# A change to a kernel

A Trainium2 kernel in Tile. Each change is traced through the code before it is run; then its result is given, and at the end why.

## The inputs

From the reference program:

~~~python
D_MODEL = 1024
BATCH = 1
SEQ = 1024
DEPTH = 1
LRU_HEADS = 16
LRU_HEAD_DIM = 64
D_LRU = LRU_HEADS * LRU_HEAD_DIM
SC_GROUPS = 8
SC_GROUP_DIM = 64
D_SC = SC_GROUPS * SC_GROUP_DIM
D_MIX = D_LRU + D_SC
D_IN = 2 * D_LRU + 3 * D_SC
LRU_CONV_WIDTH = 4
SC_CONV_WIDTH = 3
RG_C = 8.0
D_FF = 3 * D_MODEL
FFN_CONV_WIDTH = 3
EPS = 1e-6
MLA_HEADS = 4
QK_NOPE_DIM = 128
QK_ROPE_DIM = 64
QK_DIM = QK_NOPE_DIM + QK_ROPE_DIM
V_HEAD_DIM = 128
Q_LORA_RANK = 512
KV_LORA_RANK = 256
MLA_WIDTH = MLA_HEADS * V_HEAD_DIM
ROPE_THETA = 10000.0
Q_BLOCK = 128
POOL_WINDOWS = (2, 4, 8, 16)
POOL_GROUPS = len(POOL_WINDOWS)
POOL_WIDTH = D_MODEL - MLA_WIDTH
POOL_GROUP_DIM = POOL_WIDTH // POOL_GROUPS
MIX_WIDTH = MLA_WIDTH + POOL_WIDTH
IN_SPLITS = (Q_LORA_RANK, KV_LORA_RANK, QK_ROPE_DIM, MLA_WIDTH, POOL_WIDTH, POOL_WIDTH)
IN_WIDTH = sum(IN_SPLITS)
RMS_EPS = 1e-6
LN_EPS = 1e-5
_drawn_inputs = setup_inputs
def setup_inputs(seed=0):
    out = dict(first_inputs(seed))
    for name, value in second_inputs(seed + 1).items():
        if name != "x":
            out[name + "_2"] = value
    return out
def setup_inputs(seed=0):
    import zlib
    import numpy as np
    out = dict(_drawn_inputs(seed))
    spreads = {}
    factors = {'norm1_g': 3.446,
     'lru_ba': 8.0,
     'lru_bx': 8.0,
     'norm2_g': 5.073,
     'final_g': 2.819,
     'q_norm_g_2': 8.0,
     'kv_norm_g_2': 8.0,
     'pool_scale_2': 3.38,
     'ln_b_2': 2.869}
    for name, (base, spread) in spreads.items():
        noise = np.random.default_rng([zlib.crc32(name.encode()), seed]).standard_normal(out[name].shape)
        drawn = base * np.exp(spread * noise) if base else spread * noise
        out[name] = __import__('jax').numpy.asarray(drawn.astype(out[name].dtype))
    for name, factor in factors.items():
        out[name] = (out[name] * factor).astype(out[name].dtype)
    return out
~~~

## The kernel

This version passes the check below. Parts that the changes do not touch are left out, as marked.

~~~python
import math
from contextlib import ExitStack
import numpy as np
import concourse.bass as bass
import concourse.tile as tile
from concourse import mybir
from concourse._compat import with_exitstack
F32 = mybir.dt.float32
F32R = mybir.dt.float32r
BF16 = mybir.dt.bfloat16
I32 = mybir.dt.int32
AF = mybir.ActivationFunctionType
ALU = mybir.AluOpType
ADD, SUB, MUL, MAX = ALU.add, ALU.subtract, ALU.mult, ALU.max
PSUM = bass.MemoryType.PSUM
DRAM = bass.MemoryType.DRAM
P = 128
S = 1024
D = 1024
NT = 8
NU = 35
LEAD = 3
WARM = 18
RMS_EPS = 1e-6
LN_EPS = 1e-5
RG_C = 8.0
ALPHA = 2.0 ** 0.25
QK_SCALE = 192.0 ** -0.5
N_CST = 160
def shape_constants():
    c = np.zeros((P, N_CST), np.float32)
    c[:, 0:P] = np.eye(P, dtype=np.float32)
    f = (np.float64(10000.0) ** (-(np.arange(32) / 32))).astype(np.float32)
    c[:, P] = np.tile(f, 4)
    c[:, 130:146] = 1.0 / np.arange(1, 17, dtype=np.float32)
    return c
def turn_parts(e):
    x = (2.0 ** e / (2 * math.pi)) % 1.0
    parts = []
    for s in (12, 24, 36):
        q = round(x * 2.0 ** s) / 2.0 ** s
        parts.append(q)
        x -= q
    return parts
@with_exitstack
def kernel_body(ctx: ExitStack, tc: tile.TileContext, I, out):
    nc = tc.nc
    V, A, G, PE, SY = nc.vector, nc.scalar, nc.gpsimd, nc.tensor, nc.sync
    up = ctx.enter_context(tc.tile_pool(name="up", bufs=1))
    cp = ctx.enter_context(tc.tile_pool(name="cp", bufs=1))
    pp = ctx.enter_context(tc.tile_pool(name="pp", bufs=1, space=PSUM))
    dp = ctx.enter_context(tc.tile_pool(name="dp", bufs=1, space=DRAM))
    count = [0]
    def U(nm, dt=F32, shape=(P, 1024)):
        count[0] += 1
        return up.tile(list(shape), dt, name=f"{nm}_{count[0]}", tag="U", bufs=NU)
    def HT(nm, dt=F32R):
        count[0] += 1
        return up.tile([P, 8, 512], dt, name=f"{nm}_{count[0]}", tag="H", bufs=4)
    def PS(nm):
        count[0] += 1
        return pp.tile([P, 1024], F32, name=f"{nm}_{count[0]}", tag="ps", bufs=4)
    def small(nm, w, bufs=1, dt=F32):
        count[0] += 1
        return cp.tile([P, w], dt, name=f"{nm}_{count[0]}", tag=nm, bufs=bufs)
    def f(ap):
        return ap.bitcast(F32)
    def split(src, nm, shape=(P, 1024), E=V):
        hi = U(nm + "h", F32R, shape)
        lo = U(nm + "l", F32R, shape)
        A.copy(hi, src)
        E.tensor_tensor(lo, src, f(hi), SUB)
        return hi, lo
    def products(ps, terms, first=True, last=True):
        n = len(terms)
        for j, (l, r) in enumerate(terms):
            PE.matmul(ps, lhsT=l, rhs=r, start=(first and j == 0), stop=(last and j == n - 1))
    def three(l, r, li, ri):
        return [(l[0][li], r[0][ri]), (l[0][li], r[1][ri]), (l[1][li], r[0][ri])]
    cst = cp.tile([P, N_CST], F32, name="cst")
    ident = cst[:, 0:P]
    freq = cst[:, P:P + 1]
    ones = cp.tile([P, P], F32, name="ones")
    ones_r = cp.tile([P, P], F32R, name="ones_r")
    eps = cp.tile([P, 4], F32, name="eps")
    vec = cp.tile([P, 96], F32, name="vec")
    fvec = cp.tile([P, 144], F32, name="fvec")
    sp8 = cp.tile([P, 8], F32, name="sp8")
    nsp8 = cp.tile([P, 8], F32, name="nsp8")
    X = []
    for t in range(NT):
        X.append(U(f"x{t}"))
    def g_bcast(ap, nm):
        t = U(nm)
        SY.dma_start(t, ap.partition_broadcast(P))
        return t
# ... lines 97 to 104 left out
    def vec_load():
        r_lru = I["lru_conv_w"][0].rearrange("j (c p) -> (j c) p", p=P)
        SY.dma_start(rows[0:32, 0, :], r_lru)
        for j, nm in enumerate(("lru_conv_b", "lru_ba", "lru_bx", "lru_lambda")):
            dst, src = rows[32 + 8 * j:40 + 8 * j, 0, :], I[nm][0].rearrange("(c p) -> c p", p=P)
            if nm == "lru_bx":
                SY.dma_start(dst[:, 0:64], src[:, 64:128])
                SY.dma_start(dst[:, 64:128], src[:, 0:64])
            else:
                SY.dma_start(dst, src)
        SY.dma_start(rows[64:76, 0, :], I["sc_conv_w"][0].rearrange("j (c p) -> (j c) p", p=P))
        SY.dma_start(rows[76:80, 0, :], I["q_norm_g_2"].rearrange("(c p) -> c p", p=P))
# ... lines 117 to 121 left out
    def vec_setup():
        ps = PS("vecps")
# ... lines 124 to 131 left out
        V.tensor_scalar(t[0], lam, -1.0, None, MUL)
        V.tensor_tensor(t[1], lam, t[0], MAX)
        A.activation(t[2], t[1], AF.Exp, scale=-1.0)
        V.tensor_scalar(t[1], t[2], 2.0, None, ADD)
# ... lines 136 to 142 left out
        V.tensor_scalar(t[4], t[4], 2.0, None, MUL)
        V.scalar_tensor_tensor(t[4], t[0], 0.0, t[4], MAX, ADD)
        V.tensor_scalar(sp8, t[4], RG_C, None, MUL)
        V.tensor_scalar(nsp8, t[4], -RG_C, None, MUL)
    def lw(j, c):
        k = j * 8 + c
        return vec[:, k:k + 1]
    def vcol(k):
        return vec[:, k:k + 1]
    def fw(j, fi):
        k = j * 48 + fi
        return fvec[:, k:k + 1]
    due = {}
    step = [0]
    def post(delay, fn, front=False):
        due.setdefault(step[0] + delay, []).append(fn)
        if front:
            fronts.append(fn)
    soon, fronts = [], []
    def post_soon(fn):
        if soon:
            soon[-1].insert(0, fn)
        else:
            post(1, fn)
    class Chunk:
        def __init__(self, load, cut, body):
            self.load, self.cut, self.body = load, cut, body
    def w_cols(ap, c0, nm):
        st = {}
        def load():
            st["raw"] = U(nm, F32, (P, 8, P))
            SY.dma_start(st["raw"], ap[:, c0:c0 + P].rearrange("(k p) c -> p k c", p=P))
        def cut():
            st["w"] = split(st.pop("raw"), nm, (P, 8, P))
        return st, load, cut
    def w_rows(ap, r0s, nm):
        st = {}
        def load():
            st["raw"] = []
            for r0 in r0s:
                t = U(nm)
                SY.dma_start(t, ap[r0:r0 + P, :])
                st["raw"].append(t)
        def cut():
            st["w"] = [split(t, nm) for t in st.pop("raw")]
        return st, load, cut
    H = [[None, None], [None, None]]
    def mm_cols(ps, w, n, k0=0, k1=8, c0=0, c1=512):
        terms = []
        for k in range(k0, k1):
            terms += three(w, (H[0][n], H[1][n]), (slice(None), k, slice(None)), (slice(None), k, slice(c0, c1)))
        products(ps[:, n * 512 + c0:n * 512 + c1], terms, k0 == 0, k1 == 8)
    def col_chunk(ap, c0, nm, after, load=None):
        st, ld, cut = w_cols(ap, c0, nm)
        if load is not None:
            ld = lambda: load(st)
        def body(items):
            for it in items:
                it()
            ps = PS(nm)
            mm_cols(ps, st["w"], 0)
            mm_cols(ps, st["w"], 1)
            after(ps)
        ch = Chunk(ld, cut, body)
        ch.st, ch.after, ch.nm = st, after, nm
        return ch
    def mm_rows(ps, y, w, t, halves=(0, 1)):
        terms = [[], []]
        for n in halves:
            li = (slice(None), slice(t * P, (t + 1) * P))
            ri = (slice(None), slice(n * 512, (n + 1) * 512))
            for e in range(len(y)):
                terms[n] += three(y[e], w[e], li, ri)
            products(ps[:, n * 512:(n + 1) * 512], terms[n])
    def add_x(t, ps):
        V.tensor_tensor(X[t], X[t], ps, ADD)
    def row_chunk(ap, r0s, nm, get_y, take):
        st, ld, cut = w_rows(ap, r0s, nm)
        def body(items):
            y = get_y()
            todo = sorted(items, key=lambda it: it not in fronts)
            soon.append(todo)
            for t in range(NT):
                ps = PS(nm)
                mm_rows(ps, y, st["w"], t)
# ... lines 228 to 234 left out
        ch.st, ch.get_y, ch.nm = st, get_y, nm
        return ch
    def rsqrt_col(v, out, tmp):
        A.activation(tmp[:, 0:1], v, AF.Sqrt)
        newton(v, out, tmp)
    def newton(v, out, tmp):
        V.reciprocal(out, tmp[:, 0:1])
        V.tensor_tensor(tmp[:, 1:2], out, v, MUL)
        V.scalar_tensor_tensor(tmp[:, 1:2], tmp[:, 1:2], -0.5, out, MUL, MUL)
        V.scalar_tensor_tensor(out, tmp[:, 1:2], 1.5, out, ADD, MUL)
    class Norm:
        def __init__(self, gB, inplace):
            self.gB, self.inplace, self.st = gB, inplace, {}
            for a in range(2):
                for n in range(2):
                    H[a][n] = HT(f"H{a}{n}")
        def a(self, t):
            xn = U("xn")
            ss = small("ss", 4, 4)
            self.st[t] = (xn, ss)
            A.activation(xn, X[t], AF.Square, accum_out=ss[:, 0:1])
            root = A.activation(ss[:, 1:2], ss[:, 0:1], AF.Sqrt, scale=1.0 / D, bias=eps[:, 0:1])
            V.reciprocal(ss[:, 2:3], ss[:, 1:2])
            return root
        def b(self, t):
            self.b1(t, G)
            self.b2(t)
        def b1(self, t, N):
            ss = self.st[t][1]
            inv, tmp, v = ss[:, 2:3], ss[:, 3:4], ss[:, 0:1]
            N.tensor_scalar(v, v, 1.0 / D, RMS_EPS, MUL, ADD)
            N.tensor_tensor(tmp, inv, v, MUL)
            N.tensor_tensor(tmp, tmp, inv, MUL)
            N.tensor_scalar(tmp, tmp, -0.5, 1.5, MUL, ADD)
            N.tensor_tensor(inv, tmp, inv, MUL)
        def b2(self, t):
            xn, ss = self.st[t]
            dst = X[t] if self.inplace else xn
            V.scalar_tensor_tensor(dst, X[t], ss[:, 2:3], self.gB, MUL, MUL)
            self.st[t] = dst
        def T(self, t):
            self.T1(t)
            self.T2(t)
        def T1(self, t):
            src = self.st[t]
            ps = self.st[t] = PS("T")
            for k in range(8):
                PE.transpose(ps[:, k * P:(k + 1) * P], src[:, k * P:(k + 1) * P], ident)
        def T2(self, t):
            v = self.st.pop(t).rearrange("p (k t) -> p k t", k=8)
            sl = (slice(None), slice(None), slice((t % 4) * P, (t % 4 + 1) * P))
            A.copy(H[0][t // 4][sl], v)
            V.tensor_tensor(H[1][t // 4][sl], v, f(H[0][t // 4][sl]), SUB)
    def transition(tile_t, norm, first, second):
        for t in range(NT):
            tile_t(t)
            norm.a(t)
# ... lines 292 to 308 left out
    def joined(row, gname, inplace, first, second):
        g = {}
        def load():
            row.load()
            first.load()
            second.load()
            g["B"] = g_bcast(gname, "gB")
        def cut():
            row.cut()
            first.cut()
            second.cut()
        def body(items):
            todo = list(items)
            for it in todo:
                it()
            y = row.get_y()
            def tile_t(t):
                ps = PS(row.nm)
                mm_rows(ps, y, row.st["w"], t)
                add_x(t, ps)
            transition(tile_t, Norm(g["B"], inplace), first, second)
# ... lines 330 to 332 left out
    Y = {}
    xc_t, ge_t, gwt = {}, {}, {}
    LOW, HIGH = slice(0, 64), slice(64, 128)
    def gate_weights_load():
        t = gwt["raw"] = U("gates", F32, (P, 8, P))
        for nm, cols in (("lru_wa", (LOW, HIGH)), ("lru_wx", (HIGH, LOW))):
            w = I[nm][0].rearrange("(c two) i j -> two i c j", two=2)
            for rows_, half, col in zip((LOW, HIGH), (0, 1), cols):
                SY.dma_start(t[rows_, :, col], w[half])
    def stacked(src, rows_, nm, shape, twice):
        other = HIGH if rows_ == LOW else LOW
        hi = U(nm + "h", F32R, shape)
        lo = U(nm + "l", F32R, shape) if twice else hi
        A.copy(hi[rows_], src[rows_])
        V.tensor_tensor(lo[other], src[rows_], f(hi[rows_]), SUB)
        if not twice:
            return hi
        A.copy(hi[other], src[rows_])
        V.tensor_tensor(lo[rows_], src[rows_], f(hi[rows_]), SUB)
        return hi, lo
    def gate_weights_cut():
        t = gwt.pop("raw")
        gwt["w"] = [stacked(t, r, "gates", (P, 8, P), True) for r in (LOW, HIGH)]
    def lru_conv(c, ps):
        xc = U("xc")
        A.activation(xc, ps, AF.Identity, bias=vcol(32 + c), scale=lw(3, c))
        for j in range(1, 4):
            V.scalar_tensor_tensor(xc[:, j:], ps[:, :S - j], lw(3 - j, c), xc[:, j:], MUL, ADD)
        xc_t[c] = xc, [stacked(xc, r, "xc", (P, 1024), False) for r in (LOW, HIGH)]
    def lru_gates(c):
        xc, xs = xc_t[c]
        pa, pb = PS("pa"), PS("pb")
        for ps, w, x in zip((pa, pb), gwt["w"], xs):
            for n in range(2):
                ns = slice(n * 512, (n + 1) * 512)
                products(ps[:, ns], [(part[:, c, :], x[:, ns]) for part in w])
        xc_t[c] = xc
        post_soon(lambda: lru_1(c, pa, pb))
    def lru_1(c, pa, pb):
        r, i = U("r"), U("i")
        A.activation(r[LOW], pa[LOW], AF.Sigmoid, bias=vcol(40 + c)[LOW])
        A.activation(i[LOW], pa[HIGH], AF.Sigmoid, bias=vcol(48 + c)[HIGH])
        A.activation(r[HIGH], pb[HIGH], AF.Sigmoid, bias=vcol(40 + c)[HIGH])
        A.activation(i[HIGH], pb[LOW], AF.Sigmoid, bias=vcol(48 + c)[LOW])
        a, b = U("a"), U("b")
        A.activation(b, r, AF.Tanh, scale=sp8[:, c:c + 1])
# ... lines 379 to 383 left out
    def lru_2(c, a, b, i):
        A.activation(b, b, AF.Sqrt)
        V.tensor_tensor(b, b, i, MUL)
        V.tensor_tensor_scan(i, a, b, 0.0, MUL, ADD)
        G.tensor_tensor(i, i, ge_t.pop(c), MUL)
        Y[c] = split(i, f"y{c}")
    def x_chunk(c):
        def after(ps):
            post(1, lambda: lru_conv(c, ps), True)
            post(3, lambda: lru_gates(c))
        return col_chunk(w_in, c * P, f"wx{c}", after)
    def g_chunk(c):
        def gelu(ps):
            ge = U("ge")
            A.activation(ge, ps, AF.Gelu_apprx_tanh)
            ge_t[c] = ge
        return col_chunk(w_in, 1024 + c * P, f"wg{c}", lambda ps: post(1, lambda: gelu(ps)))
    sc_t = {}
    def sc_c_chunk(c):
        def ev(ps):
            t = U("scc")
            A.copy(t, ps)
            sc_t[c] = t
        return col_chunk(w_in, 2560 + c * P, f"wc{c}", lambda ps: post(1, lambda: ev(ps)))
    def sc_x_chunk(c):
        def ev(ps):
            v = sc_t[c]
            V.tensor_tensor(v, v, ps, MUL)
            o = U("sco")
            A.activation(o, v, AF.Copy, scale=vcol(64 + 2 * 4 + c))
            for j in range(1, 3):
                V.scalar_tensor_tensor(o[:, j:], v[:, :S - j], vcol(64 + (2 - j) * 4 + c), o[:, j:], MUL, ADD)
            sc_t[c] = o
        return col_chunk(w_in, 3072 + c * P, f"ws{c}", lambda ps: post(1, lambda: ev(ps)))
    def sc_b_chunk(c):
        def ev(ps):
            o = sc_t.pop(c)
            V.tensor_tensor(o, o, ps, MUL)
            Y[8 + c] = split(o, f"y{8 + c}")
        return col_chunk(w_in, 2048 + c * P, f"wb{c}", lambda ps: post(1, lambda: ev(ps)))
    def o_chunk(j):
        return row_chunk(w_out, [2 * j * P, (2 * j + 1) * P], f"wo{j}",
                         lambda: [Y.pop(2 * j), Y.pop(2 * j + 1)], add_x)
    w_up = I["w_up"][0]
    w_down = I["w_down"][0]
    NF = 24
    ff_t, GY = {}, {}
    def ff_chunk(fi, up_half):
        base = NF if up_half else 0
        def conv(ps):
            o = U("ffc")
            A.activation(o, ps, AF.Copy, scale=fw(2, base + fi))
            for j in range(1, 3):
                V.scalar_tensor_tensor(o[:, j:], ps[:, :S - j], fw(2 - j, base + fi), o[:, j:], MUL, ADD)
            if not up_half:
                A.activation(o, o, AF.Gelu_apprx_tanh)
                ff_t[fi] = o
            else:
                g = ff_t.pop(fi)
                V.tensor_tensor(o, o, g, MUL)
                GY[fi] = split(o, f"gy{fi}")
        return col_chunk(w_up, (base + fi) * P, f"wf{base + fi}", lambda ps: post(1, lambda: conv(ps)))
    def d_chunk(j):
        return row_chunk(w_down, [2 * j * P, (2 * j + 1) * P], f"wd{j}",
                         lambda: [GY.pop(2 * j), GY.pop(2 * j + 1)], add_x)
# ... lines 449 to 451 left out
    def start_load():
        def x_load(t):
            SY.dma_start(X[t], I["x"][0, t * P:(t + 1) * P, :])
# ... lines 455 to 460 left out
        g0.load()
        for t in range(4, NT):
            x_load(t)
        vec_load()
        gate_weights_load()
    def start_body(items):
        with tc.manual_schedule():
            warm = PS("warm")
            for _ in range(WARM):
                PE.matmul(warm[:, 0:P], lhsT=ones, rhs=ones, start=True, stop=True)
            norm = Norm(start_t["g"], False)
            pa, pb = PS(x0.nm), PS(g0.nm)
            for t in range(2):
# ... lines 474 to 523 left out
    chunks.append(Chunk(start_load, lambda: None, start_body))
    order = "X1 G1 C0 X2 X3 G3 G2 S0 X4 G4 B0 O0 C1 X5 G5 S1 X6 G6 B1 O1 X7 G7 C2 O2 S2 B2 O3 O4 C3 S3 B3"
    kinds = {"X": x_chunk, "G": g_chunk, "C": sc_c_chunk, "S": sc_x_chunk, "B": sc_b_chunk, "O": o_chunk}
    for w in order.split():
        chunks.append(kinds[w[0]](int(w[1:])))
    chunks.append(joined(o_chunk(5), I["norm2_g"][0, :], False, ff_chunk(0, False), ff_chunk(0, True)))
    for fi in range(1, NF):
        chunks.append(ff_chunk(fi, False))
        chunks.append(ff_chunk(fi, True))
        if fi >= 2 and fi % 2 == 0 and fi < NF - 2:
            chunks.append(d_chunk(fi // 2 - 1))
    chunks.append(d_chunk(NF // 2 - 2))
# ... lines 536 to 539 left out
    R_d = [dp.tile([P, D], F32, name=f"R{t}") for t in range(NT)]
    def pool_weights():
        t = U("pw", F32, (P, 4, P))
        SY.dma_start(t, I["pool_w_2"].rearrange("g c d -> c g d"))
        post(2, lambda: pw_t.update(w=split(t, "pw", (P, 4, P))))
    def u_chunk(g):
        def ev(ps):
            u, s = U("u"), U("us")
            A.copy(u, ps)
            src, w = u, 1
            o = s
            for lvl in range(g + 1):
                A.copy(o[:, 0:w], src[:, 0:w])
                V.tensor_tensor(o[:, w:], src[:, w:], src[:, :S - w], ADD)
                w *= 2
                if lvl < g:
                    src, o = o, (U("us2") if lvl == 0 else src)
                    if o is u:
                        raise AssertionError
            V.tensor_tensor(o[:, 0:w], o[:, 0:w], cst[:, 130:130 + w], MUL)
            V.tensor_scalar(o[:, w:], o[:, w:], 1.0 / w, None, MUL)
            V.tensor_tensor(o, o, u, SUB)
            PL[g] = split(o, "pool")
        return col_chunk(w_in2, 1344 + g * P, f"wu{g}", lambda ps: post(1, lambda: ev(ps)))
    def gb_chunk(g):
        def ev(ps):
            t = U("sgb")
            A.activation(t, ps, AF.Silu)
            pl_t[g] = t
        def mix():
            ps = PS("pm")
            cx = (slice(None), g, slice(None))
            pl = PL.pop(g)
            for n in range(2):
                ri = (slice(None), slice(n * 512, (n + 1) * 512))
                products(ps[:, n * 512:(n + 1) * 512], three(pw_t["w"], pl, cx, ri))
            post(1, lambda: fin(ps))
        def fin(ps):
            t = pl_t.pop(g)
            V.scalar_tensor_tensor(t, ps, vcol(82 + g), t, MUL, MUL)
            YB[g] = split(t, f"yb{g}")
        def after(ps):
            post(1, lambda: ev(ps))
            post(2, mix)
        return col_chunk(w_in2, 1856 + g * P, f"wgb{g}", after)
    def ob_chunk(j):
        def take(t, ps):
            if j == 0:
                V.scalar_tensor_tensor(X[t], X[t], ALPHA, ps, MUL, ADD)
            else:
                add_x(t, ps)
                G.dma_start(R_d[t], X[t])
                if t == NT - 1:
                    X.clear()
        return row_chunk(w_out2, [512 + 2 * j * P, 512 + (2 * j + 1) * P], f"wob{j}",
                         lambda: [YB.pop(2 * j), YB.pop(2 * j + 1)], take)
    rot = {}
    def angles():
        pos = I["positions_2"]
        pi = U("posi", I32, (P, 256))
        for q in range(4):
            SY.dma_start(pi[32 * q:32 * q + 32, :], pos[0, q * 256:(q + 1) * 256].partition_broadcast(32))
        w = U("angw", F32, (P, 4, 256))
        w2 = U("angw2", F32, (P, 4, 256))
        post(1, lambda: angles_2(pi, w, w2))
    def angles_2(pi, w, w2):
        ang, c, n, acc = (w[:, j, :] for j in range(4))
        q1, q2, fin, _ = (w2[:, j, :] for j in range(4))
        MAGIC = 1.5 * 2.0 ** 23
        V.tensor_copy(ang, pi)
        V.tensor_scalar(ang, ang, freq, None, MUL)
        first = True
        for e in (19, 7, -5):
            m = MAGIC * 2.0 ** e
# ... lines 614 to 616 left out
            V.tensor_scalar(n, c, 2.0 ** -e, None, MUL)
            ka, kb, kc = turn_parts(e)
            V.tensor_scalar(q1, n, ka, None, MUL)
            V.tensor_scalar(q2, q1, MAGIC, None, ADD)
            V.tensor_scalar(q2, q2, MAGIC, None, SUB)
            V.tensor_tensor(q1, q1, q2, SUB)
            V.scalar_tensor_tensor(q1, n, kb, q1, MUL, ADD)
            V.scalar_tensor_tensor(q1, n, kc, q1, MUL, ADD)
            if first:
                V.tensor_copy(acc, q1)
            else:
                V.tensor_tensor(acc, acc, q1, ADD)
            first = False
        V.scalar_tensor_tensor(acc, ang, 1.0 / (2 * math.pi), acc, MUL, ADD)
        V.tensor_scalar(q2, acc, MAGIC, None, ADD)
# ... lines 632 to 637 left out
        TP = 2 * math.pi * (1 - 2.0 ** -22)
# ... lines 639 to 641 left out
        cd = dp.tile([32, S], F32, name="cos_d")
        sd = dp.tile([32, S], F32, name="sin_d")
        nd = dp.tile([32, S], F32, name="nsin_d")
        for q in range(4):
            sl = slice(32 * q, 32 * q + 32)
            G.dma_start(cd[:, q * 256:(q + 1) * 256], c[sl, :])
            G.dma_start(sd[:, q * 256:(q + 1) * 256], q1[sl, :])
            G.dma_start(nd[:, q * 256:(q + 1) * 256], fin[sl, :])
        def reload():
            C, Sg = U("cosT"), U("sinT")
            for b in range(4):
                SY.dma_start(C[32 * b:32 * b + 32, :], cd)
                SY.dma_start(Sg[32 * b:32 * b + 32, :], nd if b % 2 == 0 else sd)
            rot["C"], rot["S"] = C, Sg
        post(1, reload)
    def rotate(ps, nm):
        a, b = U(nm + "a"), U(nm + "b")
        A.copy(a, ps)
        for r in range(4):
            o = r ^ 1
            G.dma_start(b[32 * r:32 * r + 32, :], a[32 * o:32 * o + 32, :])
        return a, b
    def rotate_2(a, b):
        V.tensor_tensor(a, a, rot["C"], MUL)
        V.tensor_tensor(b, b, rot["S"], MUL)
        V.tensor_tensor(a, a, b, ADD)
        return a
    LQ, LKV, KR, GA = {}, {}, {}, {}
    GA_d = [dp.tile([P, S], F32, name=f"GA{h}") for h in range(4)]
    def low_chunk(store, j, c0, nm, last):
        def ev(ps):
            t = U(nm)
            A.copy(t, ps)
            store[j] = t
            if last is not None:
                last()
        return col_chunk(w_in2, c0, f"{nm}{j}", lambda ps: post(1, lambda: ev(ps)))
    def low_norm(store, n, gk, width, nm):
        acc = U("lsq")
        A.activation(acc, store[0], AF.Square)
        for j in range(1, n):
            sq = U("lsq")
            A.activation(sq, store[j], AF.Square)
            V.tensor_tensor(acc, acc, sq, ADD)
        parts = split(acc, nm)
        def sums():
            ps = PS("lss")
            for h in range(2):
                hs = slice(h * 512, (h + 1) * 512)
                products(ps[:, hs], [(ones_r, x[:, hs]) for x in parts])
            post(1, lambda: fin(ps))
        def fin(ps):
            v, s, y = acc, U("lsd"), U("linv")
            V.tensor_scalar(v, ps, 1.0 / width, RMS_EPS, MUL, ADD)
            A.activation(s, v, AF.Ln, scale=2.0 ** -40)
            A.activation(y, s, AF.Exp, scale=-0.5, bias=eps[:, 3:4])
            V.tensor_tensor(s, y, v, MUL)
            V.scalar_tensor_tensor(s, s, -0.5, y, MUL, MUL)
            V.scalar_tensor_tensor(y, s, 1.5, y, ADD, MUL)
            for j in range(n):
                t = store[j]
                V.scalar_tensor_tensor(t, t, vcol(gk + j), y, MUL, MUL)
                store[j] = split(t, nm)
        post(1, sums)
    def kr_chunk():
        def load(st):
            raw = U("wkr", F32, (P, 8, P))
            src = w_in2[:, 768:832].rearrange("(k p) c -> p k c", p=P)
            SY.dma_start(raw[:, :, 0:64], src)
            SY.dma_start(raw[:, :, 64:128], src)
            st["raw"] = raw
        def ev(ps):
            a, b = rotate(ps, "kr")
            def fin():
                KR["w"] = split(rotate_2(a, b), "kk")
            post(1, fin)
        return col_chunk(w_in2, 768, "wkr", lambda ps: post(1, lambda: ev(ps)), load=load)
    def ga_chunk(h):
        def ev(ps):
            t = U(f"ga{h}")
            A.activation(t, ps, AF.Silu)
            G.dma_start(GA_d[h], t)
        return col_chunk(w_in2, 832 + h * P, f"wga{h}", lambda ps: post(1, lambda: ev(ps)))
    hooks = {}
    hooks[id(chunks[-8])] = [angles]
    chunks.append(joined(last_d, I["final_g"], True, u_chunk(0), gb_chunk(0)))
    hooks[id(chunks[-1])] = [pool_weights]
    def xq_chunk(j):
        return low_chunk(LQ, j, j * P, "xq", (lambda: low_norm(LQ, 4, 76, 512.0, "lq")) if j == 3 else None)
    def xkv_chunk(j):
        return low_chunk(LKV, j, 512 + j * P, "xkv",
                         (lambda: low_norm(LKV, 2, 80, 256.0, "lkv")) if j == 1 else None)
    QN, QT, KN, WQ, VV = {}, {}, {}, {}, []
    w_uq = I["w_uq_2"].rearrange("(k p) c -> p k c", p=P)
    w_ukv = I["w_ukv_2"]
    def q_rope_chunk(p):
        st = {}
        def load():
            raw = U("wqr", F32, (P, 4, P))
            for j in range(2):
                c0 = (2 * p + j) * 192 + 128
                SY.dma_start(raw[:, :, 64 * j:64 * j + 64], w_uq[:, :, c0:c0 + 64])
            st["raw"] = raw
        def cut():
            st["w"] = split(st.pop("raw"), "wqr", (P, 4, P))
        def body(items):
            for it in items:
                it()
            ps = PS("qr")
            for n in range(2):
                terms = []
                for k in range(4):
                    terms += three(st["w"], LQ[k], (slice(None), k), (slice(None), slice(n * 512, (n + 1) * 512)))
                products(ps[:, n * 512:(n + 1) * 512], terms)
            a, b = rotate(ps, "qr")
            post(1, lambda: q_rope_fin(a, b, p))
        return Chunk(load, cut, body)
    def q_rope_fin(a, b, p):
        hi, lo = split(rotate_2(a, b), "qr")
        G.dma_start(b[0:64, :], f(hi)[64:128, :])
        G.dma_start(f(hi)[64:128, :], f(lo)[0:64, :])
        G.dma_start(f(lo)[0:64, :], b[0:64, :])
        QT[2 * p], QT[2 * p + 1] = hi, lo
    def q_nope_chunk(p):
        st = {}
        def load():
            raw = U("wqn", F32, (P, 2, 4, P))
            for j in range(2):
                h = 2 * p + j
                SY.dma_start(raw[:, j], w_uq[:, :, h * 192:h * 192 + 128])
            st["raw"] = raw
        def cut():
            st["w"] = split(st.pop("raw"), "wqn", (P, 2, 4, P))
        def body(items):
            for it in items:
                it()
            for j in range(2):
                ps = PS("qn")
                for n in range(2):
                    terms = []
                    for k in range(4):
                        terms += three(st["w"], LQ[k], (slice(None), j, k), (slice(None), slice(n * 512, (n + 1) * 512)))
                    products(ps[:, n * 512:(n + 1) * 512], terms)
                QN[2 * p + j] = split(ps, "qn")
            if p == 1:
                LQ.clear()
        return Chunk(load, cut, body)
    def kv_chunk():
        st = {}
        def load():
            st["raw"] = []
            for k in range(2):
                t = U("wkv")
                SY.dma_start(t, w_ukv[k * P:(k + 1) * P, :])
                st["raw"].append(t)
        def cut():
            st["w"] = [split(t, "wkv") for t in st.pop("raw")]
        def body(items):
            for it in items:
                it()
            w = st["w"]
            def kn(h):
                ps = PS("kn")
                for n in range(2):
                    terms = []
                    for k in range(2):
                        terms += three(w[k], LKV[k], (slice(None), slice(h * 256, h * 256 + 128)),
                                       (slice(None), slice(n * 512, (n + 1) * 512)))
                    products(ps[:, n * 512:(n + 1) * 512], terms)
                KN[h] = split(ps, "kn")
            VV.extend([HT("Vh"), HT("Vl")])
            for t2 in range(4):
                if t2 == 3:
                    kn(0)
                ps = PS("v")
                for j in range(2):
                    t = 2 * t2 + j
                    terms = []
                    for k in range(2):
                        wv = [x.rearrange("p (h two d) -> p h two d", h=4, two=2)[:, :, 1, :] for x in w[k]]
                        li = (slice(None), slice(t * P, (t + 1) * P))
                        terms += three(LKV[k], wv, li, (slice(None),) * 3)
                    products(ps[:, j * 512:(j + 1) * 512], terms)
                v = ps.rearrange("p (t c) -> p t c", t=2)
                sl = (slice(None), slice(2 * t2, 2 * t2 + 2), slice(None))
                A.copy(VV[0][sl], v)
                V.tensor_tensor(VV[1][sl], v, f(VV[0][sl]), SUB)
            attention(kn)
        return Chunk(load, cut, body)
    kinds = {"U": u_chunk, "G": gb_chunk, "O": ob_chunk, "Q": xq_chunk, "K": xkv_chunk, "R": lambda j: kr_chunk(),
             "A": ga_chunk, "r": q_rope_chunk, "n": q_nope_chunk, "V": lambda j: kv_chunk()}
    for w in "U1 G1 U2 G2 U3 O0 G3 K0 K1 R0 Q0 Q1 Q2 Q3 O1 A0 A1 r0 n0 r1 n1 A2 A3 V0".split():
        chunks.append(kinds[w[0]](int(w[1:])))
        if w == "A2":
            hooks[id(chunks[-1])] = [lambda: masks_make()]
    masks = []
    def masks_make():
        pos = I["positions_2"]
        hk, lk = U("hk"), U("lk")
        pk = U("pk", I32)
        SY.dma_start(pk, pos[0, :].partition_broadcast(P))
        qm = U("qm", I32, (P, 16))
        pq, qi = qm[:, 0:8], qm[:, 8:16]
        SY.dma_start(pq, pos[0, :].rearrange("(i p) -> p i", p=P))
        qf = U("qf", F32, (P, 16))
        hq, lq = qf[:, 0:8], qf[:, 8:16]
        ki = U("ki", I32)
        V.tensor_scalar(ki, pk, 12, None, ALU.arith_shift_right)
        V.tensor_scalar(hk, ki, 4096.0, None, MUL)
        V.tensor_scalar(ki, pk, 4095, None, ALU.bitwise_and)
        V.tensor_copy(lk, ki)
        V.tensor_scalar(qi, pq, 12, None, ALU.arith_shift_right)
        V.tensor_scalar(hq, qi, -4096.0, None, MUL)
        V.tensor_scalar(qi, pq, 4095, None, ALU.bitwise_and)
        V.tensor_copy(lq, qi)
        def make(i):
            m = U("mtmp")
            if i % 2 == 0:
                masks.append(U("mask", BF16, (P, 2, S)))
            G.tensor_scalar(m, hk, 1.0, hq[:, i:i + 1], MUL, ADD)
            V.scalar_tensor_tensor(m, lk, lq[:, i:i + 1], m, SUB, ADD)
            V.tensor_scalar(masks[i // 2][:, i % 2, :], m, 0.0, -1e30, ALU.is_gt, MUL)
        for i in range(NT):
            post(i // 3, lambda i=i: make(i))
    def attention(kn):
        N = 32
        sm_t, pt_t, ya, wo, Rt = {}, {}, {}, {}, {}
        def scores(n):
            h, i = divmod(n, 8)
            ps = PS("s")
            qs = (slice(None), slice(i * P, (i + 1) * P))
            for b in range(2):
                ks = (slice(None), slice(b * 512, (b + 1) * 512))
                terms = three(QN[h], KN[h], qs, ks)
                terms.append((QT[h][qs], KR["w"][0][ks]))
                terms.append((QT[h][qs], KR["w"][1][ks]))
                products(ps[:, b * 512:(b + 1) * 512], terms)
            s = U("sc")
            st = small("st", 4, 4)
            V.tensor_tensor_reduce(s, ps, masks[i // 2][:, i % 2, :], 1.0, -3.0e38, ADD, MAX, st[:, 0:1])
            V.tensor_scalar(st[:, 1:2], st[:, 0:1], -QK_SCALE, None, MUL)
            A.activation(s, s, AF.Exp, scale=QK_SCALE, bias=st[:, 1:2], accum_out=st[:, 2:3])
            sm_t[n] = s, st
        def weights(n):
            s, st = sm_t[n]
            V.reciprocal(st[:, 3:4], st[:, 2:3])
            A.activation(s, s, AF.Copy, scale=st[:, 3:4])
        def turn(n):
            s, _ = sm_t.pop(n)
            if n % 2 == 0:
                pt_t[n // 2] = HT("PT")
            pt = pt_t[n // 2]
            ps = PS("t")
            for k in range(8):
                PE.transpose(ps[:, k * P:(k + 1) * P], s[:, k * P:(k + 1) * P], ident)
            v = ps.rearrange("p (k q) -> p k q", k=8)
            hi = pt[:, :, (n % 2) * P:(n % 2 + 1) * P]
            lo = pt[:, :, 256 + (n % 2) * P:256 + (n % 2 + 1) * P]
            A.copy(hi, v)
            V.tensor_tensor(lo, v, f(hi), SUB)
        def values(j):
            h, q = divmod(j, 4)
            pt = pt_t.pop(j)
            ps = PS("o")
            terms = []
            for k in range(8):
                li = (slice(None), k, slice(h * P, (h + 1) * P))
                vh, vl = VV[0][li], VV[1][li]
                ph, pl = pt[:, k, 0:256], pt[:, k, 256:512]
                terms += [(vh, ph), (vh, pl), (vl, ph)]
            products(ps[:, 0:256], terms)
            qs = slice(q * 256, (q + 1) * 256)
            g = GA[h][:, qs]
            if q == 0:
                ya[h] = U("yah", F32R), U("yal", F32R)
            V.tensor_tensor(g, g, ps[:, 0:256], MUL)
            A.copy(ya[h][0][:, qs], g)
            V.tensor_tensor(ya[h][1][:, qs], g, f(ya[h][0][:, qs]), SUB)
        def gate_load(h):
            GA[h] = U("ga")
            SY.dma_start(GA[h], GA_d[h])
        gate_load(0)
        for n in range(N + 3):
            if n % 8 == 5 and n // 8 < 3:
                gate_load(n // 8 + 1)
            if n < N:
                scores(n)
                if n % 8 == 1 and n // 8 >= 1:
                    h = n // 8
                    for e in ([0, 1] if h == 1 else [h]):
                        t = U("wo2")
                        SY.dma_start(t, w_out2[e * P:(e + 1) * P, :])
                        wo[e] = t
                if n % 8 == 4 and n // 8 >= 1:
                    h = n // 8
                    for e in ([0, 1] if h == 1 else [h]):
                        wo[e] = split(wo[e], "wo2")
            if n < 3:
                kn(n + 1)
            if 2 <= n < N + 2:
                turn(n - 2)
            if n >= 4 and n % 2 == 0:
                values((n - 4) // 2)
            if n < N:
                weights(n)
            if N - 4 <= n < N:
                t = n - (N - 4)
                Rt[t] = U("rt")
                SY.dma_start(Rt[t], R_d[t])
            if n == N - 2:
                gB, bB = g_bcast(I["ln_g_2"][0, :], "lng"), g_bcast(I["ln_b_2"][0, :], "lnb")
            if n >= N:
                last_product(n - N, ya, wo, Rt, gB, bB)
        for t in range(3, NT):
            last_product(t, ya, wo, Rt, gB, bB)
    def last_product(t, ya, wo, Rt, gB, bB):
        if t + 2 < NT and t + 2 not in Rt:
            Rt[t + 2] = U("rt")
            SY.dma_start(Rt[t + 2], R_d[t + 2])
        r = Rt[t]
        last = t >= NT - 2
        y, w = [ya[h] for h in range(4)], [wo[h] for h in range(4)]
        if t == NT - 1:
            ps = [PS("o2"), PS("o2")]
            for n in range(2):
                mm_rows(ps[n], y, w, t, (n,))
        else:
            ps = [PS("o2")] * 2
            mm_rows(ps[0], y, w, t)
        bs = small("bs", 12, 2)
        st = small("lst", 8, 2)
        halves = [slice(0, 512), slice(512, 1024)]
        for h, hs in enumerate(halves):
            V.tensor_tensor(r[:, hs], r[:, hs], ps[h][:, hs], ADD)
            V.bn_stats(bs[:, 6 * h:6 * h + 6], r[:, hs])
        V.bn_aggr(st[:, 0:2], bs)
        v, inv, tmp, nb = st[:, 2:3], st[:, 3:4], st[:, 4:6], st[:, 6:7]
        V.tensor_scalar(v, st[:, 1:2], LN_EPS, None, ADD)
        if not last:
            rsqrt_col(v, inv, tmp)
            V.scalar_tensor_tensor(nb, st[:, 0:1], -1.0, inv, MUL, MUL)
            A.activation(r, r, AF.Identity, bias=nb, scale=inv)
            G.tensor_tensor(r, r, gB, MUL)
            G.tensor_tensor(r, r, bB, ADD)
            SY.dma_start(out[0, t * P:(t + 1) * P, :], r)
        else:
            A.activation(tmp[:, 0:1], v, AF.Sqrt)
            V.scalar_tensor_tensor(r[:, halves[0]], r[:, halves[0]], st[:, 0:1], gB[:, halves[0]], SUB, MUL)
            newton(v, inv, tmp)
            V.scalar_tensor_tensor(r[:, halves[1]], r[:, halves[1]], st[:, 0:1], gB[:, halves[1]], SUB, MUL)
            for hs in halves:
                if t == NT - 1:
                    V.scalar_tensor_tensor(r[:, hs], r[:, hs], inv, bB[:, hs], MUL, ADD)
                else:
                    A.activation(r[:, hs], r[:, hs], AF.Copy, scale=inv)
                    G.tensor_tensor(r[:, hs], r[:, hs], bB[:, hs], ADD)
                SY.dma_start(out[0, t * P:(t + 1) * P, hs], r[:, hs])
    n = len(chunks)
    for s in range(min(LEAD, n)):
        chunks[s].load()
    chunks[0].cut()
    for s in range(n):
# ... lines 1004 to 1014 left out
    for s in range(n, n + 8):
        step[0] = s
        for it in due.pop(s, []):
            it()
_INS = ['x', 'norm1_g', 'w_in', 'lru_conv_w', 'lru_conv_b', 'lru_wa', 'lru_ba', 'lru_wx', 'lru_bx',
        'lru_lambda', 'sc_conv_w', 'w_out', 'norm2_g', 'w_up', 'ffn_conv_w', 'w_down', 'final_g',
        'positions_2', 'w_in_2', 'q_norm_g_2', 'w_uq_2', 'kv_norm_g_2', 'w_ukv_2', 'pool_w_2',
        'pool_scale_2', 'w_out_2', 'ln_g_2', 'ln_b_2']
_OUT = ((1, 1024, 1024), 'float32')
def kernel(**inputs):
    import concourse.bacc as _bacc
    from concourse.bass_utils import run_bass_kernel_spmd as _run
    nc = _bacc.Bacc("TRN2", target_bir_lowering=False, num_devices=1)
    arrays, aps = {}, {}
    for name in _INS + ["cst"]:
        a = shape_constants() if name == "cst" else np.ascontiguousarray(inputs[name])
        arrays[f"in_{name}_dram"] = a
        aps[name] = nc.dram_tensor(f"in_{name}_dram", a.shape, mybir.dt.from_np(a.dtype), kind="ExternalInput").ap()
    o = nc.dram_tensor("out_0_dram", _OUT[0], mybir.dt.from_np(np.dtype(_OUT[1])), kind="ExternalOutput").ap()
    with tile.TileContext(nc) as tc:
        kernel_body(tc, aps, o)
    r = _run(nc, [arrays], core_ids=[0])
    return r.results[0]["out_0_dram"]
~~~

## The check

Each version is built for the chip and then run in the instruction-level simulator with its race detector on. The run must end, and the outputs must be finite and agree with the reference within bounds. A version can fail by a data race, a semaphore race, a deadlock, NaN or inf, wrong values, a read of memory that it has not written, or a refusal by the build. The simulator fills memory that was never written with NaN and refuses most reads of bytes that still belong to an earlier tile. Tile gives a tile its slot at its first write; tiles of one tag take their slots in the order in which the code first writes them, while other ready work may be reordered; a deadlock over slots is found when the kernel is built.

## Change 1, to the kernel above

~~~diff
--- before.py
+++ after.py
@@ -826,7 +826,11 @@
                 sl = (slice(None), slice(2 * t2, 2 * t2 + 2), slice(None))
                 A.copy(VV[0][sl], v)
                 V.tensor_tensor(VV[1][sl], v, f(VV[0][sl]), SUB)
-            attention(kn)
+            rv = nc.values_load(in_order, min_val=0, max_val=1, skip_runtime_bounds_check_because="it is the result of a comparison")
+            with tc.If(rv != 0) as ordered:
+                attention(kn, True)
+            with ordered.Else():
+                attention(kn, False)
         return Chunk(load, cut, body)
     kinds = {"U": u_chunk, "G": gb_chunk, "O": ob_chunk, "Q": xq_chunk, "K": xkv_chunk, "R": lambda j: kr_chunk(),
              "A": ga_chunk, "r": q_rope_chunk, "n": q_nope_chunk, "V": lambda j: kv_chunk()}
@@ -835,6 +839,7 @@
         if w == "A2":
             hooks[id(chunks[-1])] = [lambda: masks_make()]
     masks = []
+    in_order = cp.tile([1, 1], I32, name="in_order")
     def masks_make():
         pos = I["positions_2"]
         hk, lk = U("hk"), U("lk")
@@ -845,6 +850,16 @@
         SY.dma_start(pq, pos[0, :].rearrange("(i p) -> p i", p=P))
         qf = U("qf", F32, (P, 16))
         hq, lq = qf[:, 0:8], qf[:, 8:16]
+        rounded = U("order")[0:1, :]
+        ends = cp.tile([1, 12], F32, name="ends")
+        most, least, below = ends[:, 0:4], ends[:, 4:8], ends[:, 8:12]
+        V.tensor_copy(rounded, pk[0:1, :])
+        blocks = rounded.rearrange("p (b k) -> p b k", b=4)
+        V.tensor_reduce(most, blocks, mybir.AxisListType.X, MAX)
+        V.tensor_reduce(least, blocks, mybir.AxisListType.X, ALU.min)
+        V.tensor_tensor(below[:, 0:3], most[:, 0:3], least[:, 1:4], ALU.is_lt)
+        V.tensor_reduce(below[:, 3:4], below[:, 0:3], mybir.AxisListType.X, ALU.min)
+        V.tensor_copy(in_order, below[:, 3:4])
         ki = U("ki", I32)
         V.tensor_scalar(ki, pk, 12, None, ALU.arith_shift_right)
         V.tensor_scalar(hk, ki, 4096.0, None, MUL)
@@ -863,22 +878,25 @@
             V.tensor_scalar(masks[i // 2][:, i % 2, :], m, 0.0, -1e30, ALU.is_gt, MUL)
         for i in range(NT):
             post(i // 3, lambda i=i: make(i))
-    def attention(kn):
+    def attention(kn, causal):
         N = 32
+        def seen(i):
+            return 2 * (i // 2 + 1) if causal else NT
         sm_t, pt_t, ya, wo, Rt = {}, {}, {}, {}, {}
         def scores(n):
             h, i = divmod(n, 8)
             ps = PS("s")
             qs = (slice(None), slice(i * P, (i + 1) * P))
-            for b in range(2):
-                ks = (slice(None), slice(b * 512, (b + 1) * 512))
+            w = seen(i) * P
+            for b in range((w + 511) // 512):
+                ks = (slice(None), slice(b * 512, min(w, (b + 1) * 512)))
                 terms = three(QN[h], KN[h], qs, ks)
                 terms.append((QT[h][qs], KR["w"][0][ks]))
                 terms.append((QT[h][qs], KR["w"][1][ks]))
-                products(ps[:, b * 512:(b + 1) * 512], terms)
-            s = U("sc")
+                products(ps[ks], terms)
+            s = U("sc")[:, 0:w]
             st = small("st", 4, 4)
-            V.tensor_tensor_reduce(s, ps, masks[i // 2][:, i % 2, :], 1.0, -3.0e38, ADD, MAX, st[:, 0:1])
+            V.tensor_tensor_reduce(s, ps[:, 0:w], masks[i // 2][:, i % 2, 0:w], 1.0, -3.0e38, ADD, MAX, st[:, 0:1])
             V.tensor_scalar(st[:, 1:2], st[:, 0:1], -QK_SCALE, None, MUL)
             A.activation(s, s, AF.Exp, scale=QK_SCALE, bias=st[:, 1:2], accum_out=st[:, 2:3])
             sm_t[n] = s, st
@@ -892,11 +910,12 @@
                 pt_t[n // 2] = HT("PT")
             pt = pt_t[n // 2]
             ps = PS("t")
-            for k in range(8):
+            kb = seen(n % 8)
+            for k in range(kb):
                 PE.transpose(ps[:, k * P:(k + 1) * P], s[:, k * P:(k + 1) * P], ident)
-            v = ps.rearrange("p (k q) -> p k q", k=8)
-            hi = pt[:, :, (n % 2) * P:(n % 2 + 1) * P]
-            lo = pt[:, :, 256 + (n % 2) * P:256 + (n % 2 + 1) * P]
+            v = ps.rearrange("p (k q) -> p k q", k=8)[:, 0:kb]
+            hi = pt[:, 0:kb, (n % 2) * P:(n % 2 + 1) * P]
+            lo = pt[:, 0:kb, 256 + (n % 2) * P:256 + (n % 2 + 1) * P]
             A.copy(hi, v)
             V.tensor_tensor(lo, v, f(hi), SUB)
         def values(j):
@@ -904,7 +923,7 @@
             pt = pt_t.pop(j)
             ps = PS("o")
             terms = []
-            for k in range(8):
+            for k in range(seen(2 * q)):
                 li = (slice(None), k, slice(h * P, (h + 1) * P))
                 vh, vl = VV[0][li], VV[1][li]
                 ph, pl = pt[:, k, 0:256], pt[:, k, 256:512]
~~~

### Trace

1. Hunks in order.
- kv_chunk: `attention(kn)` becomes `values_load(in_order, ...)`, then `tc.If` with `attention(kn, True)` and `Else` with `attention(kn, False)`. Both bodies use tags U (35 slots), H (4), ps (4), st, bs, lst.
- Before masks_make: `in_order`, a [1,1] int32 tile in cp.
- masks_make: one more U tile (`order`), one [1,12] tile `ends`, and six Vector instructions.
- attention: parameter `causal` and `seen(i)`, giving 2, 2, 4, 4, 6, 6, 8, 8 when causal, else 8.
- scores: width `w = seen(i) * P`, ps and mask sliced to w, `s` a slice of a U tile.
- turn: kb blocks instead of 8.
- values: `range(seen(2 * q))` instead of 8.

2. The predicate. `pk` holds the positions broadcast to all partitions, by `SY.dma_start(pk, pos[0, :].partition_broadcast(P))`. The whole of `pk[0:1, :]` is therefore written before the copy into `rounded`. Four blocks of 256 give `most` and `least` of width 4. `below[:, 0:3]` compares most[0..2] with least[1..3], and column 3 is written by the second reduce before the copy into `in_order`. Every column read has been written. Rounding int32 to fp32 is monotone, so a strict inequality after rounding implies one before it. All Vector operands start at partition 0 in SBUF, so no two inputs lie in different quadrants. The copy gives 0 or 1, which fits min_val and max_val.

3. Is `in_order` ready when it is loaded? masks_make is the hook of chunk A2, while the load is in V0's body, two chunks later. The name is bound once in kernel_body before either closure runs. Tile tracks the dependency from the copy. Closed, apart from the body of the chunk loop, which is left out.

4. Does the causal width drop a needed key? For i=0, w=256: queries 0-127 lie in block 0, and every key from 256 on has a larger position when the predicate holds. For i=3, w=512: queries 384-511 lie in block 1, and keys from 512 on are larger. For i=7, w=1024. The dropped keys are exactly ones that the mask sets to -1e30, whose exponentials are zero. Each row keeps its own key, because its block is included. The sum in `st[:, 2:3]` is unchanged.

5. Slices in scores. For i=0, `range((256 + 511) // 512)` is one trip with ks = 0:256. For i=4, w=768, there are two trips: 0:512 and 512:768, each within one bank. `ps[ks]` covers exactly columns 0:w, which is what the reduce reads. Turn at n=0 transposes 2 blocks and reads 2. At n=5 both counts are 6. Values for q=0 reads k=0,1, and both n=0 and n=1 wrote kb=2, in hi columns 0:256 and lo columns 256:512. For q=3 all 8 were written. No unwritten read is found.

6. New cp space: `in_order` 4 bytes and `ends` 48 bytes per partition. U is 35 × 4096 = 143360 bytes and H is 4 × 16384 = 65536, together 208896. About 208 KiB is usable by the Trainium skill's SBUF page, so about 4,000 remain. Printed cp tiles: 640 + 512 + 512 + 16 + 384 + 576 + 32 + 32 = 2704, with ss, st, bs and lst adding 64 + 64 + 96 + 64 = 288, giving 2992. The new 52 bytes make 3044. Tiles on left-out lines cannot be added in; what is printed fits.

7. Now the two branches and the slots. Question: which U tiles does the first body need that the second body reads too? A tile's release depends on all of its accessors. If both bodies access a tile, its last accessor is in the Else body, so nothing inside the If body can free its slot. The tiles written before the If and read in both bodies:
- `masks`: 4 (one per pair of i).
- `QN`: 4 heads × hi, lo = 8, from `QN[2 * p + j] = split(ps, "qn")`.
- `QT`: 4, from `QT[2 * p], QT[2 * p + 1] = hi, lo` for two p.
- `KR["w"]`: 2.
- `KN[0]`: 2, from `kn(0)` at t2 == 3.
- `w = st["w"]` of kv_chunk: 2 splits = 4, read by `kn(n + 1)` in both bodies.
- `LKV`: 2 splits = 4, read by the same kn.
Sum: 28. That leaves 7 slots for the If body, even with every other U tile released.

8. How did the single body fit? After `kn(3)` at n=2 the last readers of w and LKV are done, which returns 8 slots. QN[0] and KN[0] follow after scores(7). In the changed code none of these comes back during the If body, because the Else body runs kn(1), kn(2), kn(3) and scores(0..31) again on the same tiles.

9. Run the If body with 7 free slots, in first-write order. GA[0] takes 1. n=0: sc0 takes 2, then `kn(1)` splits into slots 3 and 4. n=1: sc1 takes 5, `kn(2)` takes 6 and 7. n=2: sc2 must wait. Can turn(0) run ahead of it? Its PT comes from H, where VV holds 2 of 4, and its ps slot is free (s2, kn3 and t0 make three). So turn(0) frees sc0, and sc2 gets that slot.

10. Next is KN[3]'s hi, which waits for sc1. turn(1) needs ps behind s3: kn3, s3 and t1 make three, so it runs and frees sc1. KN[3]'s lo then waits for sc2. turn(2) has ps kn3, s3, s4, t2, four of four, and PT1 is the fourth H tile; it runs and frees sc2. KN[3]'s lo takes that slot. Held now: GA[0] 1, KN[1] 2, KN[2] 2, KN[3] 2, which is 7 of 7.

11. sc3 is next in the U order. KN[1] is released only after scores(8..15), KN[2] after scores(16..23), KN[3] after scores(24..31), and all of those need sc tiles behind sc3. GA[0] is released after values(3), which needs turn(7) and so sc7, and whose `ya[0]` tiles are also later U tiles. The 28 older tiles wait for the Else body, which comes after the If body. No free slot can appear: the cycle is closed. This holds with the most favourable reordering, and does not depend on which branch would be taken at run time.

12. Remaining places. Python state is safe across the two calls: `GA`, `KN` and `ya` are rewritten by the second call, `KN[0]` remains bound from outside, and `masks`, `QN` and `QT` are not popped. `VV` holds 2 H slots in both bodies and PT cycles through 2. R_d and GA_d are DRAM tiles, only read in both. The `order` tile's last reader is an early reduce, so it adds no lasting pressure.

13. Weighing. The arithmetic of the causal shortcut stands, and so does its predicate. The duplicated body keeps 28 U tiles alive through the first branch and needs 6 for KN[1..3] and 1 for GA[0], leaving none for sc3. The forecast is a deadlock over tag U, found as the kernel is built, before any data is computed. A release of those tiles inside the If body would be the only escape, and the Else body's reads of the same tiles speak against it.

Verdict before the run: it deadlocks (chance of passing: 6 in 100).

### Result

The version deadlocked.

~~~text
DeadlockException: Deadlock detected!
Tile sc_1152_10169 (needed by I-10171, InstCustomDveAnt from kernel.py::899) is waiting for a slot of tag 'U' of pool 'up' (bufs=35); all of that tag's slots are held by ga_1130_10065, kkh_1002_9107, kkl_1003_9108, knh_1127_10038, knh_1135_10091, knh_1141_10121, knh_1147_10151, knl_1128_10039, knl_1136_10092, knl_1142_10122, knl_1148_10152, lkvh_1000_9100, lkvh_998_9095, lkvl_1001_9101, lkvl_999_9096, mask_1102_9831, mask_1105_9840, mask_1113_9906, mask_1118_9967, qnh_1069_9655, qnh_1072_9684, qnh_1087_9769, qnh_1090_9798, qnl_1070_9656, qnl_1073_9685, qnl_1088_9770, qnl_1091_9799, qrh_1066_96 [cut]
If the tiles on a line above must be live at the same time, raise bufs= for their tag or give some of them another tag.
  line 1053, in kernel: with tile.TileContext(nc) as tc:
~~~

## Trying a fix

Steps 7 to 11 found it: sc_1152 finds all 35 slots of tag 'U' held, among them ga_1130, the KN pairs and the mask, qnh, qnl, lkvh and lkvl tiles that the Else body still reads. The list is cut after qrh_1066. Shorter branches, one pair per head, are needed.

~~~diff
--- before.py
+++ after.py
@@ -828,8 +828,7 @@
                 V.tensor_tensor(VV[1][sl], v, f(VV[0][sl]), SUB)
             rv = nc.values_load(in_order, min_val=0, max_val=1, skip_runtime_bounds_check_because="it is the result of a comparison")
-            with tc.If(rv != 0) as ordered:
-                attention(kn, True)
-            with ordered.Else():
-                attention(kn, False)
+            for h in range(1, 4):
+                kn(h)
+            attention(rv)
         return Chunk(load, cut, body)
     kinds = {"U": u_chunk, "G": gb_chunk, "O": ob_chunk, "Q": xq_chunk, "K": xkv_chunk, "R": lambda j: kr_chunk(),
@@ -879,8 +878,8 @@
         for i in range(NT):
             post(i // 3, lambda i=i: make(i))
-    def attention(kn, causal):
-        N = 32
+    def attention(rv):
+        mode = {}
         def seen(i):
-            return 2 * (i // 2 + 1) if causal else NT
+            return 2 * (i // 2 + 1) if mode["causal"] else NT
         sm_t, pt_t, ya, wo, Rt = {}, {}, {}, {}, {}
         def scores(n):
@@ -932,6 +931,4 @@
             qs = slice(q * 256, (q + 1) * 256)
             g = GA[h][:, qs]
-            if q == 0:
-                ya[h] = U("yah", F32R), U("yal", F32R)
             V.tensor_tensor(g, g, ps[:, 0:256], MUL)
             A.copy(ya[h][0][:, qs], g)
@@ -940,37 +937,33 @@
             GA[h] = U("ga")
             SY.dma_start(GA[h], GA_d[h])
-        gate_load(0)
-        for n in range(N + 3):
-            if n % 8 == 5 and n // 8 < 3:
-                gate_load(n // 8 + 1)
-            if n < N:
-                scores(n)
-                if n % 8 == 1 and n // 8 >= 1:
-                    h = n // 8
-                    for e in ([0, 1] if h == 1 else [h]):
-                        t = U("wo2")
-                        SY.dma_start(t, w_out2[e * P:(e + 1) * P, :])
-                        wo[e] = t
-                if n % 8 == 4 and n // 8 >= 1:
-                    h = n // 8
-                    for e in ([0, 1] if h == 1 else [h]):
-                        wo[e] = split(wo[e], "wo2")
-            if n < 3:
-                kn(n + 1)
-            if 2 <= n < N + 2:
-                turn(n - 2)
-            if n >= 4 and n % 2 == 0:
-                values((n - 4) // 2)
-            if n < N:
-                weights(n)
-            if N - 4 <= n < N:
-                t = n - (N - 4)
-                Rt[t] = U("rt")
-                SY.dma_start(Rt[t], R_d[t])
-            if n == N - 2:
-                gB, bB = g_bcast(I["ln_g_2"][0, :], "lng"), g_bcast(I["ln_b_2"][0, :], "lnb")
-            if n >= N:
-                last_product(n - N, ya, wo, Rt, gB, bB)
-        for t in range(3, NT):
+        def head(h, causal):
+            mode["causal"] = causal
+            for m in range(11):
+                n = 8 * h + m
+                if m < 8:
+                    scores(n)
+                if 2 <= m < 10:
+                    turn(n - 2)
+                if m >= 4 and m % 2 == 0:
+                    values((n - 4) // 2)
+                if m < 8:
+                    weights(n)
+        for h in range(4):
+            gate_load(h)
+            ya[h] = split(GA[h], "ya")
+            if h >= 1:
+                for e in ([0, 1] if h == 1 else [h]):
+                    t = U("wo2")
+                    SY.dma_start(t, w_out2[e * P:(e + 1) * P, :])
+                    wo[e] = split(t, "wo2")
+            with tc.If(rv != 0) as ordered:
+                head(h, True)
+            with ordered.Else():
+                head(h, False)
+        for t in range(4):
+            Rt[t] = U("rt")
+            SY.dma_start(Rt[t], R_d[t])
+        gB, bB = g_bcast(I["ln_g_2"][0, :], "lng"), g_bcast(I["ln_b_2"][0, :], "lnb")
+        for t in range(NT):
             last_product(t, ya, wo, Rt, gB, bB)
     def last_product(t, ya, wo, Rt, gB, bB):
~~~

Computing KN[1..3] first peaks at 34 held U tiles, then returns w and LKV. The tiles held across the four branches number 29, 30, 29 and 28, leaving at least five slots where sc needs three. Both branches overwrite one ya pair, already written by the split outside. Remaining risk lies in reusing the loaded value in four If blocks and in the joins after them, which the first fault kept untested. Chance of passing: 72 in 100.

The patched version deadlocked.

~~~text
DeadlockException: Deadlock detected!
Tile sc_1143_10128 (needed by I-10121, BassTileConditionalBlock from kernel.py::959) is waiting for a slot of tag 'U' of pool 'up' (bufs=35); only 29 of that tag's slots are held (by ga_1139_10115, kkh_1002_9107, kkl_1003_9108, knh_1127_10038, knh_1131_10077, knh_1134_10094, knh_1137_10111, knl_1128_10039, knl_1132_10078, knl_1135_10095, knl_1138_10112, mask_1102_9831, mask_1105_9840, mask_1113_9906, mask_1118_9967, qnh_1069_9655, qnh_1072_9684, qnh_1087_9769, qnh_1090_9798, qnl_1070_9656, qnl_1073_9685, qnl_1088_9770, qnl_1091_9799, qrh_1066_9623, qrh_1084_9737, qrl_1067_9624, qrl_1085_9738,  [cut]
If the tiles on a line above must be live at the same time, raise bufs= for their tag or give some of them another tag.
  line 1046, in kernel: with tile.TileContext(nc) as tc:
~~~

### A second try, on top of the first

The run shows that the first try's patch fell short: its cause named the crowd of shared tiles, and sc_1143 now waits with only 29 slots held, but the If still cannot start. The held list is cut; 4 masks, 8 QN, 4 QT, 2 KR, 8 KN and GA make 27, likely with the ya pair. The waiting instruction is the BassTileConditionalBlock, scheduled as a discrete unit. One head calls `U("sc")` eight times per branch, 16 in all, against 6 free slots; likely the unit wants them together. `HT("PT")` asks for 8 against 2 free, and `PS` and `small("st", 4, 4)` ask likewise beyond four. The repair has to supply few tiles per block: three sc, two PT, four PSUM and four st tiles, made once outside and reused by both branches.

~~~diff
--- before.py
+++ after.py
@@ -880,4 +880,11 @@
     def attention(rv):
         mode = {}
+        sc_r = [U("sc") for _ in range(3)]
+        pt_r = [HT("PT") for _ in range(2)]
+        st_r = [small("st", 4, 4) for _ in range(4)]
+        ps_r = [PS("at") for _ in range(4)]
+        def next_ps():
+            ps_r.append(ps_r.pop(0))
+            return ps_r[-1]
         def seen(i):
             return 2 * (i // 2 + 1) if mode["causal"] else NT
@@ -885,5 +892,5 @@
         def scores(n):
             h, i = divmod(n, 8)
-            ps = PS("s")
+            ps = next_ps()
             qs = (slice(None), slice(i * P, (i + 1) * P))
             w = seen(i) * P
@@ -894,6 +901,6 @@
                 terms.append((QT[h][qs], KR["w"][1][ks]))
                 products(ps[ks], terms)
-            s = U("sc")[:, 0:w]
-            st = small("st", 4, 4)
+            s = sc_r[n % 3][:, 0:w]
+            st = st_r[n % 4]
             V.tensor_tensor_reduce(s, ps[:, 0:w], masks[i // 2][:, i % 2, 0:w], 1.0, -3.0e38, ADD, MAX, st[:, 0:1])
             V.tensor_scalar(st[:, 1:2], st[:, 0:1], -QK_SCALE, None, MUL)
@@ -907,7 +914,7 @@
             s, _ = sm_t.pop(n)
             if n % 2 == 0:
-                pt_t[n // 2] = HT("PT")
+                pt_t[n // 2] = pt_r[n // 2 % 2]
             pt = pt_t[n // 2]
-            ps = PS("t")
+            ps = next_ps()
             kb = seen(n % 8)
             for k in range(kb):
@@ -921,5 +928,5 @@
             h, q = divmod(j, 4)
             pt = pt_t.pop(j)
-            ps = PS("o")
+            ps = next_ps()
             terms = []
             for k in range(seen(2 * q)):
~~~

No branch makes a tile any more. The block first writes three U tiles against six free, two H beside VV, and four each of ps and st. Across heads U holds at most 33 of 35. In code order turn(n-3) precedes scores(n), and values(j) precedes the turn that reuses its PT, so Tile can order the reuse. The new risk is a tile first written inside If and again inside Else, with reuse of the loaded value still untested. Chance of passing: 66 in 100.

The patched version passed the check.

The run confirms the patch as a whole in the simulator, though not on a chip; it cures the fault. It gives up the overlap between heads, the early gate loads and `last_product` beside the last head. No run tested the rings singly. That the unit "wants them together" is a guess: change 1's If got past its start with 7 free. "U holds at most 33" omits raw `wo2` tiles, which add one or two.

## Why change 1 failed

A tile is released only after all its accessors (the Tile rule). Both calls of `attention` read tiles made before the `tc.If`, so nothing inside the first body could return their slots. Before change 1 one body held the last reads: `kn(3)` returned 8 slots, and QN[0] and KN[0] ended with the first head. Of the tiles that filled the tag, only the 28 made before the If are read by the Else body; GA[0] and KN[1..3] are made anew there, and were stuck because their own readers came behind the waiting score tile.

The second fault was of another kind. Tile schedules a conditional block as a discrete unit, and with six slots of `U` free the first head's block could not start while each branch made its own tiles. With sc, PT, st and PSUM tiles made once outside and shared, it starts. The runs show that much, not which count the scheduler demands nor which ring was needed.

On a chip. The build stops while the instructions are being ordered, so no program exists and nothing reaches a chip.

The trace in hindsight. Steps 7 to 11 decided it. The tile numbering from `ga_1130` makes `sc_1152` the tile of n=3, as step 11 has it.

One slip in step 2: `below[:, 3:4]` is written by the third `V.tensor_reduce`, not the second; it still comes before the copy into `in_order`, so the step's conclusion stands. Step 6 counts bare bytes, while Tile pads SBUF tiles to 32 bytes per partition: `in_order` takes 32 and `ends` 64, so the new space is 96 bytes and not 52. With the other printed tiles padded too, the sum is 3264, which is still below the about 4,000 that remain.

Step 3 left the unprinted chunk loop open, and step 6 could not add the left-out tiles. The patched version keeps the predicate and the narrowed widths, builds, and agrees with the reference. A pass does not show that both branches were run, since one set of positions takes one of them.

To carry over. When a body is duplicated into an If and an Else, count per tag every tile written before the branch that either body, or code after it, still touches as held through the whole first body, then add that body's own long-lived tiles and compare with `bufs`; tiles that a branch makes for itself are a separate demand, which free slots at its start may not meet.
